# A change to a kernel

A Trainium2 kernel in raw Bass. Each change is traced through the code before it is run; then its result is given, and at the end why.

## The inputs

From the reference program:

~~~python
D_MODEL = 1024
BATCH = 1
SEQ = 256
DEPTH = 2
N_MIXERS = 2
D_FF = 2816
NORM_EPS = 1e-6
N_NORMS = 6
MACARON_WEIGHT = 0.5
GLA_HEADS = 4
GLA_DK = D_MODEL // 2
GLA_DV = D_MODEL
GLA_HK = GLA_DK // GLA_HEADS
GLA_HV = GLA_DV // GLA_HEADS
GLA_RANK = 16
GLA_GATE_NORMALIZER = 16.0
GLA_CHUNK = 64
GLA_IN = 2 * GLA_DK + 2 * GLA_DV + GLA_RANK
SSD_EXPAND = 2
SSD_DI = SSD_EXPAND * D_MODEL
SSD_HEADDIM = 64
SSD_HEADS = SSD_DI // SSD_HEADDIM
SSD_STATE = 128
SSD_GROUPS = 8
SSD_HPG = SSD_HEADS // SSD_GROUPS
SSD_CONV = 4
SSD_CHUNK = 64
SSD_CONV_DIM = SSD_DI + 2 * SSD_GROUPS * SSD_STATE
SSD_IN = SSD_DI + SSD_CONV_DIM + SSD_HEADS
kernel_name = 'hybrid_gla_ssd_macaron_sandwich'
_drawn_inputs = setup_inputs
def setup_inputs(seed: int = 0) -> dict:
    key = jax.random.key(seed)
    ks = jax.random.split(key, 20)
    f32 = jnp.float32
    n_gla = (DEPTH + 1) // 2
    n_ssd = DEPTH // 2
    def nrm(k, shape, scale):
        return jax.random.normal(k, shape, f32) * scale
    x = nrm(ks[0], (BATCH, SEQ, D_MODEL), 1.0)
    ffn_w_gate = nrm(ks[1], (DEPTH, 2, D_MODEL, D_FF), D_MODEL ** -0.5)
    ffn_w_up = nrm(ks[2], (DEPTH, 2, D_MODEL, D_FF), D_MODEL ** -0.5)
    ffn_w_down = nrm(ks[3], (DEPTH, 2, D_FF, D_MODEL), D_FF ** -0.5)
    norm_gain = 1.0 + nrm(ks[4], (DEPTH, N_NORMS, D_MODEL), 0.05)
    gla_w_in = nrm(ks[5], (n_gla, D_MODEL, GLA_IN), D_MODEL ** -0.5)
    gla_w_gk2 = nrm(ks[6], (n_gla, GLA_RANK, GLA_DK), GLA_RANK ** -0.5)
    gla_b_gk = nrm(ks[7], (n_gla, GLA_DK), 0.1)
    gla_norm = 1.0 + nrm(ks[8], (n_gla, GLA_DV), 0.05)
    gla_w_out = nrm(ks[9], (n_gla, GLA_DV, D_MODEL), GLA_DV ** -0.5)
    ssd_w_in = nrm(ks[10], (n_ssd, D_MODEL, SSD_IN), D_MODEL ** -0.5)
    ssd_conv_w = nrm(ks[11], (n_ssd, SSD_CONV, SSD_CONV_DIM), SSD_CONV ** -0.5)
    ssd_conv_b = nrm(ks[12], (n_ssd, SSD_CONV_DIM), 0.05)
    dt0 = jnp.exp(jax.random.uniform(ks[13], (n_ssd, SSD_HEADS), f32, math.log(1e-3), math.log(0.1)))
    ssd_dt_bias = dt0 + jnp.log(-jnp.expm1(-dt0))
    ssd_A_log = jnp.log(jax.random.uniform(ks[14], (n_ssd, SSD_HEADS), f32, 1.0, 16.0))
    ssd_D = 1.0 + nrm(ks[15], (n_ssd, SSD_HEADS), 0.1)
    ssd_norm = 1.0 + nrm(ks[16], (n_ssd, SSD_DI), 0.05)
    ssd_w_out = nrm(ks[17], (n_ssd, SSD_DI, D_MODEL), SSD_DI ** -0.5)
    return {'x': x, 'ffn_w_gate': ffn_w_gate, 'ffn_w_up': ffn_w_up, 'ffn_w_down': ffn_w_down,
            'norm_gain': norm_gain, 'gla_w_in': gla_w_in, 'gla_w_gk2': gla_w_gk2, 'gla_b_gk': gla_b_gk,
            'gla_norm': gla_norm, 'gla_w_out': gla_w_out, 'ssd_w_in': ssd_w_in, 'ssd_conv_w': ssd_conv_w,
            'ssd_conv_b': ssd_conv_b, 'ssd_dt_bias': ssd_dt_bias, 'ssd_A_log': ssd_A_log, 'ssd_D': ssd_D,
            'ssd_norm': ssd_norm, 'ssd_w_out': ssd_w_out}
def setup_inputs(seed=0):
    import zlib
    import numpy as np
    out = dict(_drawn_inputs(seed))
    spreads = {}
    factors = {}
    for name, (base, spread) in spreads.items():
        noise = np.random.default_rng([zlib.crc32(name.encode()), seed]).standard_normal(out[name].shape)
        drawn = base * np.exp(spread * noise) if base else spread * noise
        out[name] = __import__('jax').numpy.asarray(drawn.astype(out[name].dtype))
    for name, factor in factors.items():
        out[name] = (out[name] * factor).astype(out[name].dtype)
    return out
~~~

## The kernel

This version passes the check below. Parts that the changes do not touch are left out, as marked.

~~~python
from contextlib import ExitStack
import concourse.bass as bass
from concourse import mybir
ALU = mybir.AluOpType
ACT = mybir.ActivationFunctionType
F32 = mybir.dt.float32
F32R = mybir.dt.float32r
I32 = mybir.dt.int32
P = 128
T = 256
NT = T // P
D = 1024
KD = D // P
D_FF = 2816
UW = 256
# ... lines 16 to 18 left out
CH = 64
HPG = 4
HD = 64
GLA_H = 4
GLA_RANK = 16
SSD_G = 8
SSD_H = 32
DI = 2048
CONV = 4
MAGIC = float(0x5F3759DF)
SLOT_P1, SLOT_P2, SLOT_P3, SLOT_O = 0, 1, 2, 3
# ... lines 30 to 38 stand in the diff
def uses_in(kind, slot):
    if kind == "ffn":
        return (0, 0, NF - NF // 2, NF // 2)[slot]
    first = (-1, -1, 0, 0)[slot] if kind in PAIRED else 0
# ... lines 43 to 75 left out
class Links:
    def __init__(self, eng, sem):
        self.eng, self.sem, self.base, self.k = eng, sem, 0, 0
    def __call__(self, ins):
        self.start(ins)
        self.wait()
    def start(self, ins):
        self.k += 1
        ins.then_inc(self.sem, 1)
    def wait(self):
        self.eng.wait_ge(self.sem, self.base + self.k)
    def body(self, i, start, per):
        self.before = self.base + self.k
        self.base, self.k = i * per + (self.before - start * per), 0
    def after(self, n, per):
        assert self.k == per, (self.k, per)
        self.base, self.k = self.before + n * per, 0
def trunk(nc, x, ffn_w_gate, ffn_w_up, ffn_w_down, norm_gain, gla_w_in, gla_w_gk2, gla_b_gk,
          gla_norm, gla_w_out, ssd_w_in, ssd_conv_w, ssd_conv_b, ssd_dt_bias, ssd_A_log, ssd_D,
          ssd_norm, ssd_w_out, out):
    with ExitStack() as ctx:
        def sb(name, shape, dt=F32):
            return ctx.enter_context(nc.sbuf_tensor(name, shape, dt))
        def sem(name):
            return ctx.enter_context(nc.semaphore(name))
        raw = sb("raw", [P, 4, UNIT])
        ws = sb("ws", [P, 4, 2, UNIT], F32R)
# ... lines 103 to 109 stand in the diff
        feat = sb("feat", [P, 4, CONV - 1 + T])
        ca = sb("ca", [P, 4, T])
        fm = sb("fm", [P, 4, T])
# ... lines 113 to 119 stand in the diff
        yn = sb("yn", [P, NT, 256])
        dtw = sb("dtw", [P, KD, SSD_H])
# ... lines 122 to 129 stand in the diff
        xtok = scr[:, 0, 0:512].rearrange("p (t n) -> p t n", t=NT)
        st = scr[:, 0, 512:1280].rearrange("p (c n) -> p c n", c=3)
        bcb = scr[:, 0, 1280:1664]
        prow = zs[:, 0, 0:2 * P].rearrange("p (a n) -> p a n", a=2)
        lrw = exps[:, 0:KD * GLA_RANK].rearrange("p (k n) -> p k n", k=KD)
# ... lines 135 to 140 stand in the diff
        sm = sb("sm", [P, 48])
        ps = ctx.enter_context(nc.psum_tensor("ps", [P, 8, 512], F32))
        grow = zf[0:12 * KD, 0, 0:P]
        JUNK = scr[:, 1, 0:D]
        NORMED = scr[:, 0, :].rearrange("p (t d) -> p t d", t=NT)
        EPS_COL = {1.0: sm[:, 30:31], 0.5: sm[:, 31:32]}
        DUMMY = sm[:, 29:30]
        SS = [[sm[:, 2 * t + n:2 * t + n + 1] for n in range(2)] for t in range(NT)]
        SP, E0, ROOT, ROOTP, ME0, MH, RPOST, TMP, MHP, RPRE, TMPP = (
# ... lines 150 to 157 stand in the diff
        hi_done = [sem(f"hi_done{s}") for s in range(4)]
        lo_done = [sem(f"lo_done{s}") for s in range(4)]
# ... lines 160 to 179 left out
        r_row, lr_scaled, r_squared = sem("r_row"), sem("lr_scaled"), sem("r_squared")
# ... lines 181 to 187 stand in the diff
        e_mm, e_out, w_done = sem("e_mm"), sem("e_out"), sem("w_done")
        upd_mm, state_done = sem("upd_mm"), sem("state_done")
        in_mm, off_mm = sem("in_mm"), sem("off_mm")
        y_done, y_sq, y_out, yn_done = sem("y_done"), sem("y_sq"), sem("y_out"), sem("yn_done")
# ... lines 192 to 197 left out
        def _(sp):
            def at(value):
                return value if isinstance(value, int) else sp.snap(value)
            def cols(w, col, n=UW):
                return w.rearrange("(k p) n -> p k n", p=P)[:, :, bass.ds(col, n)]
            def load_cols(slot, w, col, count):
                dst = raw[:, slot, :].rearrange("p (k n) -> p k n", k=KD)
# ... lines 205 to 207 left out
                for h in (1, 0):
                    ks = slice(h * KD // 2, (h + 1) * KD // 2)
                    sp.dma_start(dst[:, ks, :], src[:, ks, :]).then_inc(loaded[slot], 16)
            def load_two(slot, w, col0, col1, count):
                dst = raw[:, slot, :].rearrange("p (k c n) -> p k c n", k=KD, c=2)
# ... lines 213 to 217 left out
            def load_rows(slot, w, row, count):
                dst = raw[:, slot, :].rearrange("p (j n) -> p j n", j=2)
# ... lines 220 to 224 left out
            def quarter(w, slot, q):
                dst = raw[:, slot, :].rearrange("p (k n) -> p k n", k=KD)
# ... lines 227 to 331 left out
        def _(pool):
            step = Links(pool, consts)
            step(pool.memset(ident[:, :], 0.0))
            step(pool.affine_select(out=ident[:, :], in_=ident[:, :], compare_op=ALU.not_equal, fill=1.0, base=0,
                                    pattern=[[-1, P]], channel_multiplier=1))
# ... lines 337 to 343 left out
            rows = "(t c) -> t c"
            for dst, src in (
# ... lines 346 to 355 left out
                    (dtw[:, :, :], ssd_w_in[0].rearrange("(k p) n -> p k n", p=P)[:, :, 6144:6144 + SSD_H])):
                pool.dma_start(dst, src).then_inc(params_in, 16)
# ... lines 358 to 371 stand in the diff
                if not scan:
                    return
                G = groups_before("ssd")
                hs = bass.ds((g - 1) * HPG, HPG)
                def heads(ap, n):
                    return ap.rearrange("p t (h o) -> p t h o", o=1).broadcast_to([P, n, HPG, HD])
# ... lines 378 to 384 stand in the diff
                if not (isinstance(g, int) and g == 1):
                    pool.wait_ge(y_out, 2 * (g - 1 + G))
                for t in range(NT):
                    pool.tensor_tensor(out=by_head(dx)[:, t], in0=by_head(xtok)[:, t],
                                       in1=hb[:, 1, hs].rearrange("p (h o) -> p h o", o=1).broadcast_to([P, HPG, HD]),
                                       op=ALU.mult).then_inc(tok_mul, 1)
            for b in range(NPH):
                if b > 0:
# ... lines 393 to 407 stand in the diff
            def hi(slot, count):
# ... lines 409 to 411 left out
                act.activation(ws[:, slot, 0, :], raw[:, slot, :], ACT.Copy).then_inc(hi_done[slot], 1)
            def tiles_out(slot, count, banks, outs, done, scales=(1.0, 1.0)):
                for c in range(2):
                    act.wait_ge(tile_mm[slot], count * 2 + c + 1)
                    act.activation(outs[c], ps[:, banks + c, 0:T], ACT.Copy, scale=scales[c]).then_inc(done, 1)
            def post_square(b, t, n):
                if n == 0:
                    act.wait_ge(y_half, NT * (b - 1) + t + 1)
                else:
                    act.wait_ge(tile_mm[SLOT_P3], 2 * used_before(b, SLOT_P3) - 1 + t)
                act.activation(JUNK[:, n * 512:(n + 1) * 512], ps[:, 2 * t + n, :], ACT.Square,
                               accum_out=SS[t][n]).then_inc(sq_post, 1)
                if n == 0:
                    w = weight_of(b - 1)
                    act.wait_ge(sq_post, 4 * (b - 1) + 2 * t + 1)
                    act.activation(E0[t], SS[t][0], ACT.Identity, scale=1.0 / (D * w ** 2),
                                   bias=EPS_COL[w]).then_inc(sq_eps, 1)
# ... lines 429 to 563 left out
            def gla_start(ph, n0):
                unit = gate_units_before(ph)
                def pair_out(t):
                    act.wait_ge(gu_mm, unit * 2 + t + 1)
                    act.wait_ge(r_done, NT * ph + t + 1)
                    act.activation(zf[:, t, :], ps[:, t, 0:UW], ACT.Copy, scale=RPRE[t]).then_inc(p2_out, 1)
                    act.wait_ge(r_squared, 1)
                    act.activation(vs[:, t, :], ps[:, t, UW:2 * UW], ACT.Copy, scale=R2[:, t:t + 1]).then_inc(p3_out, 1)
# ... lines 572 to 574 left out
                act.activation(lrT, ps[0:GLA_RANK, C, 0:T], ACT.Copy).then_inc(small_out, 1)
# ... lines 576 to 580 left out
                act.activation(et, et, ACT.Exp, scale=-1.0).then_inc(gla_act, 1)
                tiles_out(SLOT_P3, n0[SLOT_P3], 2, [ca[:, c, :] for c in range(2)], p1_out)
                act.wait_ge(gla_act, 1)
                act.activation(et, et, ACT.Ln, bias=1.0).then_inc(gla_act, 1)
# ... lines 585 to 587 left out
                act.activation(exps[:, 2048:3072], b16, ACT.Exp, scale=nrm).then_inc(gla_act, 1)
                act.activation(edl[:, 0, 0:16], b16.rearrange("p (n i) -> p n i", i=CH)[:, :, CH - 1], ACT.Exp,
                               scale=nrm).then_inc(gla_act, 1)
                act.wait_ge(gla_dve, 4)
                act.activation(exps[:, 0:1024], dm, ACT.Exp, scale=nrm).then_inc(gla_act, 1)
# ... lines 593 to 598 stand in the diff
                act.activation(dtT, ps[0:SSD_H, C, 0:T], ACT.Copy).then_inc(small_out, 1)
# ... lines 600 to 618 stand in the diff
                    tile = c if c < 2 else 8 * c
                    act.activation(fm[:, c, :], ca[:, c, :], ACT.Silu, bias=pcol[:, 1, tile:tile + 1]).then_inc(feat_done, 1)
                tiles_out(SLOT_P3, n0[SLOT_P3], C, [zf[:, t, :] for t in range(2)], p3_out)
            def mixer(ph, kind, n):
# ... lines 623 to 626 left out
                def body(g, proj, scan, outp):
                    if not scan and not outp:
                        return
                    first = isinstance(g, int) and g == 1
                    if scan:
                        if not first:
                            if ssd:
                                act.wait_ge(y_done, g - 1)
                            else:
                                act.wait_ge(y_out, 2 * (g - 1 + G))
                        act.wait_ge(p3_out if ssd else p2_out, 2 * (g - 1 + G) + 2)
# ... lines 638 to 651 left out
                    if scan:
                        act.wait_ge(tok_T, g - 1 + G + 1)
                        if ssd:
                            if not first:
                                act.wait_ge(tok_mul, 4 * (g - 1))
                            act.activation(xtok[:, :, :].rearrange("p t n -> p (t n)"), ps[:, E, :],
                                           ACT.Copy).then_inc(tok_out, 1)
                        else:
                            act.activation(xw[:, :, 0:P], ps[:, E, 0:2 * P].rearrange("p (t n) -> p t n", t=2),
                                           ACT.Copy).then_inc(tok_out, 1)
# ... lines 662 to 666 left out
                    if scan and ssd:
                        act.wait_ge(e_mm, g - 1 + G + 1)
                        act.activation(bcb[:, :], ps[:, C, 0:384], ACT.Copy).then_inc(e_out, 1)
                    if scan and not proj:
                        transposed(A)
                    if isinstance(g, int) and g == n - 1:
                        for q in range(NQ):
                            gate_up_hi(gate_units_before(ph + 1), q, ph + 1)
# ... lines 675 to 680 stand in the diff
                        act.activation(fm[:, c, :], ca[:, c, :], ACT.Silu,
                                       bias=pcol[:, 1, bass.ds(tile, 1)]).then_inc(feat_done, 1)
# ... lines 683 to 689 left out
                    if scan:
                        act.wait_ge(off_mm, g - 1 + G + 1)
# ... lines 692 to 718 left out
        def _(dve):
# ... lines 720 to 938 left out
            def convolution(g, c0):
                for k in range(CONV):
                    for j in range(2):
# ... lines 942 to 944 left out
                        if k == 0:
                            ins = dve.tensor_scalar(ca[:, c, :], src, tap, None, ALU.mult)
                        else:
                            dve.wait_ge(conv_step, 16 * g + (4 * c0 + 2 * k + j - 1))
                            ins = dve.scalar_tensor_tensor(out=ca[:, c, :], in0=src, scalar=tap, in1=ca[:, c, :],
                                                           op0=ALU.mult, op1=ALU.add)
                        ins.then_inc(conv_step, 1)
            def ssd_start(n0):
# ... lines 953 to 958 left out
                dve.scalar_tensor_tensor(out=v[TB], in0=v[TA], scalar=-1.0, in1=v[TA], op0=ALU.mult, op1=ALU.max).then_inc(ssd_dve, 1)
                e, den, s, s2, q = v[TB], v[DT], v[CS], v[CSL], v[WST]
                dve.wait_ge(ssd_act, 2)
# ... lines 962 to 968 left out
                step(dve.scalar_tensor_tensor(out=q, in0=q, scalar=1.0, in1=s, op0=ALU.add, op1=ALU.mult))
                step(dve.tensor_scalar(v[TA], v[TA], 0.0, None, ALU.max))
                step(dve.scalar_tensor_tensor(out=v[DT], in0=q, scalar=2.0, in1=v[TA], op0=ALU.mult, op1=ALU.add))
                dve.scalar_tensor_tensor(out=v[DA], in0=v[DT], scalar=-1.0, in1=over_t(hb[:, 0, :]), op0=ALU.mult,
# ... lines 973 to 997 stand in the diff
                lo(SLOT_P2, n0[SLOT_P2] + 1)
            def mixer(ph, kind, n):
                G = groups_before(kind)
# ... lines 1001 to 1003 left out
                def by_head(ap):
                    return ap.rearrange("p (h d) -> p h d", h=HPG)
                def heads(ap, rows=P):
                    return ap.rearrange("p (h d) -> p h d", d=1).broadcast_to([rows, HPG, HD])
                def body(g, proj, scan, outp):
                    if not scan and not outp:
                        return
                    first = isinstance(g, int) and g == 1
                    c0 = g * 2 + 2 * G
                    def transposed(bank):
                        par = 0 if scan else 1
                        for j in range(2):
                            dve.wait_ge(yT_hi, 2 * (g - 2 + G) + 2)
                            dve.scalar_tensor_tensor(out=hT[:, par, j, 1, :], in0=ps[:, bank, j * T:(j + 1) * T],
                                                     scalar=pcol[:, 1, bass.ds(2 * g + (gain0 - 4 + j), 1)],
                                                     in1=hT[:, par, j, 0, :].bitcast(F32), op0=ALU.mult,
                                                     op1=ALU.subtract).then_inc(yT_lo, 1)
                    if outp and (proj or not scan):
                        transposed(C)
                    if proj:
                        if ssd:
                            dve.wait_ge(p1_out, c0 + 2)
                            dve.wait_ge(feat_done, 4 * (g + G))
# ... lines 1027 to 1046 stand in the diff
                    if isinstance(g, int) and g == n - 1:
                        for q in range(2):
                            gate_up_lo(gate_units_before(ph + 1), q)
                    elif proj:
# ... lines 1051 to 1071 stand in the diff
                            convolution(g, 2)
                        else:
                            decayed(g, c0, (1, 3, 0))
                    if scan:
                        if not first:
                            dve.wait_ge(yT_mm, g - 1 + G)
                        if ssd:
                            dve.wait_ge(tok_mul, 4 * g)
                            dve.wait_ge(in_mm, g)
                            y_all = yn[:, :, :].rearrange("p t n -> p (t n)")
# ... lines 1082 to 1096 stand in the diff
                            dve.wait_ge(zs_done, g - 1 + G + 1)
                            for t in range(NT):
                                dve.wait_ge(y_sq, 2 * (g - 1 + G) + t + 1)
                                dve.tensor_tensor(yn[:, t, :], ps[:, A + t, 0:256], zs[:, t, :], ALU.mult).then_inc(y_out, 1)
# ... lines 1101 to 1109 left out
                    if scan:
# ... lines 1111 to 1122 left out
                        for t in range(NT):
                            dve.tensor_scalar(yn[:, t, :], yn[:, t, :], y[:, t:t + 1], None, ALU.mult).then_inc(yn_done, 1)
# ... lines 1125 to 1136 left out
            dve.wait_ge(consts, CONST_EPS)
            boundary(0)
            dve.wait_ge(consts, CONST_ALL)
            for ph, (kind, layer, which) in enumerate(PHASES):
                if kind == "ffn":
                    ffn(ph)
                elif kind == "gla":
                    gla_start(ph, first_use(ph))
                    dve.wait_ge(gla_act, 7)
# ... lines 1146 to 1152 stand in the diff
        def _(pe):
            def gate_up(k, t, bank):
                for a, b in ((0, 0), (0, 1), (1, 0)):
                    mm = pe.matmul(ps[:, bank + t, :].rearrange("p (s n) -> p s n", s=2), xT[:, k, a, t * P:(t + 1) * P],
# ... lines 1157 to 1166 left out
            def down_half(slot, par, t, n, first=False, last=False):
                for j in range(2):
                    for a, b in ((0, 0), (0, 1), (1, 0)):
                        off = j * D + n * 512
                        mm = pe.matmul(ps[:, 2 * t + n, :], hT[:, par, j, a, t * P:(t + 1) * P], ws[:, slot, b, off:off + 512],
                                       start=(first and j + a + b == 0), stop=(last and j == 1 and a == 1),
                                       skip_group_check=True)
# ... lines 1174 to 1217 left out
            def split(slot, count):
                pe.wait_ge(lo_done[slot], count + 1)
# ... lines 1220 to 1331 left out
            def ssd_start(ph, n0):
# ... lines 1333 to 1338 left out
                for t in range(NT):
                    mm = pe.transpose(ps[:, E, t * SSD_H:(t + 1) * SSD_H], dtT[:, t * P:(t + 1) * P], ident[0:SSD_H, 0:SSD_H])
                mm.then_inc(dt_T, 1)
                split(SLOT_P1, n0[SLOT_P1])
                feature_tiles(SLOT_P1, A)
# ... lines 1344 to 1377 stand in the diff
                ssd = kind == "ssd"
                def body(g, proj, scan, outp):
                    if not scan and not outp:
                        return
                    first = isinstance(g, int) and g == 1
                    last = not proj and not scan
                    c0 = g * 2 + 2 * G
                    if proj:
                        split(SLOT_P1, g + n0[SLOT_P1])
                        if scan and not first:
                            pe.wait_ge(y_out, c0 - 2)
                        if scan:
                            pe.wait_ge(p2_out, c0)
# ... lines 1391 to 1432 left out
                    if scan:
                        if outp and proj:
# ... lines 1435 to 1447 stand in the diff
                        add_output(g - 2)
# ... lines 1449 to 1454 left out
                    if scan:
# ... lines 1456 to 1458 left out
                        if not ssd:
                            pe.wait_ge(w_done, 2 * (g - 1 + G) + 2)
                        if ssd:
# ... lines 1462 to 1474 stand in the diff
                            pe.wait_ge(yT_lo, 2 * (g - 2 + G) + 2)
# ... lines 1476 to 1504 stand in the diff
                zeros = zr[:, :].rearrange("p (o n) -> p o n", o=1).broadcast_to([P, 4, P])
                for _ in range(count):
                    pe.matmul(ps[:, 0, :].rearrange("p (o n) -> p o n", o=4), zr[:, :], zeros, start=True, stop=True,
                              skip_group_check=True)
            pe.wait_ge(consts, CONST_IDENT + 1)
            warm(5)
            pe.wait_ge(grow_in, 16)
            pe.transpose(ps[:, 3, 0:12 * KD], grow, ident[0:12 * KD, 0:12 * KD]).then_inc(gains_T, 1)
# ... lines 1513 to 1529 left out
def kernel(**inputs):
# ... lines 1531 to 1537 stand in the diff
        arrays[f"in_{name}"] = a
        args.append(nc.dram_tensor(f"in_{name}", a.shape, mybir.dt.from_np(a.dtype), kind="ExternalInput").ap())
    args.append(nc.dram_tensor("out_y", (1, T, D), F32, kind="ExternalOutput").ap())
# ... lines 1541 to 1543 left out
~~~

## The check

Each version is built for the chip and then run in the instruction-level simulator with its race detector on. The run must end, and the outputs must be finite and agree with the reference within bounds. A version can fail by a data race, a semaphore race, a deadlock, NaN or inf, wrong values, a read of memory that it has not written, or a refusal by the build. The simulator fills memory that was never written with NaN and refuses most reads of bytes that still belong to an earlier tile.

## Change 1, to the kernel above

~~~diff
--- before.py
+++ after.py
@@ -30,9 +30,11 @@
 SLOT_DOWN = 2, 3
 NQ = 4
 QW = UNIT // NQ
-CONST_IDENT, CONST_EPS, CONST_ALL = 2, 5, 18
+CONST_IDENT, CONST_EPS, CONST_ALL = 2, 5, 12
 SSD_WEIGHTS = 4
-SSD_STEPS, GLA_STEPS = 19, 15
+SSD_STEPS, GLA_STEPS = 16, 15
+DECAYS_FIRST = 4
+GROUP_COLS = HPG * T
 PHASES = [("ffn", 0, 0), ("gla", 0, 0), ("ffn", 0, 1), ("ffn", 1, 0), ("ssd", 0, 0), ("ffn", 1, 1)]
 NPH = len(PHASES)
 PAIRED = ("gla",)
@@ -103,7 +105,7 @@
         xres = sb("xres", [P, NT, D])
         xT = sb("xT", [P, KD, 2, T], F32R)
         hT = sb("hT", [P, 2, 2, 2, T], F32R)
-        exps = sb("exps", [P, 4096])
+        exps = sb("exps", [P, SSD_G * GROUP_COLS])
         scr = sb("scr", [P, 2, 2048])
         gpost = sb("gpost", [P, D])
         gcol = sb("gcol", [P, 12 * KD])
@@ -113,7 +115,7 @@
         xdt = sb("xdt", [P, NT, 256])
         xw = sb("xw", [P, NT, 256])
         dx = sb("dx", [P, NT, 256])
-        wm = sb("wm", [P, NT, HPG, CH])
+        wm = sb("wm", [P, NT, HPG, P])
         zf = sb("zf", [P, NT, 256])
         zs = sb("zs", [P, NT, 256])
         vs = sb("vs", [P, NT, 256])
@@ -122,8 +124,7 @@
         sw = sb("sw", [P, KD, 2, SSD_H], F32R)
         ident = sb("ident", [P, P])
         tri = sb("tri", [P, P])
-        blk = sb("blk", [P, P])
-        half = sb("half", [P, 2, P])
+        ones = sb("ones", [P, P])
         mask = sb("mask", [P, CH])
         zr = sb("zr", [P, P], F32R)
         pcol = sb("pcol", [P, 2, P])
@@ -135,6 +136,8 @@
         wgk = xdt[0:GLA_RANK, :, :].rearrange("p t n -> p (t n)")
         lrT = dx[0:GLA_RANK, 0, :]
         dtT = xw[0:SSD_H, 0, :]
+        csT = dx[0:SSD_H, 0, :]
+        cs_rows = nc.dram_tensor("cs_rows", (SSD_H, T), F32, kind="Internal").ap()
         hb = sb("hb", [P, 3, SSD_H])
         dtv = sb("dtv", [P, 8, NT, SSD_H])
         edl = sb("edl", [P, 4, SSD_H])
@@ -150,8 +153,8 @@
             [sm[:, o + t:o + t + 1] for t in range(NT)] for o in (4, 6, 10, 12, 32, 34, 36, 38, 40, 42, 44))
         R, R2 = sm[:, 42:44], sm[:, 46:48]
         GAINED = scr[:, 1, D:2 * D], scr[:, 0, D:2 * D]
-        R_ROWS = scr[:, 0, :], exps[:, 2048:4096]
         DT, DA, CS, CSL, WST, CDEC, TA, TB = range(8)
+        NEG = DA
         A, B, C, E = 4, 5, 6, 7
         GG0, GS0, GB0 = 32, 40, 56
         loaded = [sem(f"loaded{s}") for s in range(4)]
@@ -181,7 +184,9 @@
         small_hi, small_lo, small_mm, small_out, dt_T = (sem(n) for n in (
             "small_hi", "small_lo", "small_mm", "small_out", "dt_T"))
         gla_mm, gla_dve, gla_act = sem("gla_mm"), sem("gla_dve"), sem("gla_act")
-        ssd_mm, ssd_dve, ssd_act, ssd_r = sem("ssd_mm"), sem("ssd_dve"), sem("ssd_act"), sem("ssd_r")
+        ssd_mm, ssd_dve, ssd_act = sem("ssd_mm"), sem("ssd_dve"), sem("ssd_act")
+        cs_copied, cs_stored, decay_done = sem("cs_copied"), sem("cs_stored"), sem("decay_done")
+        cs_loaded = [sem(f"cs_loaded{g}") for g in range(SSD_G)]
         p1_out, p2_out, p3_out = sem("p1_out"), sem("p2_out"), sem("p3_out")
         conv_step, feat_done = sem("conv_step"), sem("feat_done")
         tok_T, tok_out, tok_mul = sem("tok_T"), sem("tok_out"), sem("tok_mul")
@@ -358,14 +363,10 @@
             step(pool.memset(tri[:, :], 1.0))
             step(pool.affine_select(out=tri[:, :], in_=tri[:, :], compare_op=ALU.is_ge, fill=0.0, base=0,
                                     pattern=[[1, P]], channel_multiplier=-1))
-            step(pool.memset(tri[0:CH, CH:P], 0.0))
-            step(pool.memset(blk[:, :], 0.0))
-            step(pool.memset(half[:, :, :], 0.0))
+            step(pool.memset(ones[:, :], 1.0))
             for c in range(2):
                 r = slice(c * CH, (c + 1) * CH)
                 step(pool.tensor_copy(mask[r, :], tri[r, r]))
-                step(pool.memset(blk[r, r], 1.0))
-                step(pool.memset(half[r, c, :], 1.0))
             step(pool.memset(feat[:, :, 0:CONV - 1], 0.0))
             assert step.k == CONST_ALL
             def side_products(g, proj, scan, outp):
@@ -378,7 +379,8 @@
                 def by_head(buf):
                     return buf[:, :, :].rearrange("p t (h d) -> p t h d", h=HPG)
                 pool.wait_ge(tok_out, g - 1 + G + 1)
-                pool.tensor_tensor(out=by_head(xw), in0=by_head(xtok), in1=heads(dtv[:, WST, :, hs], NT),
+                pool.tensor_tensor(out=by_head(xw)[:, 0], in0=by_head(xtok)[:, 0],
+                                   in1=dtv[:, WST, 0, hs].rearrange("p (h o) -> p h o", o=1).broadcast_to([P, HPG, HD]),
                                    op=ALU.mult).then_inc(tok_mul, 1)
                 pool.tensor_tensor(out=by_head(xdt), in0=by_head(xtok), in1=heads(dtv[:, DT, :, hs], NT),
                                    op=ALU.mult).then_inc(tok_mul, 1)
@@ -393,15 +395,12 @@
                     pool.wait_ge(post_read, 4 * b)
                     pool.dma_start(gpost[:, :], gain_row(2 * b + 1)).then_inc(gpost_in, 16)
                 if PHASES[b][0] == "ssd":
-                    pool.wait_ge(ssd_dve, 2)
-                    for t in range(NT):
-                        pool.tensor_tensor(
-                            out=R_ROWS[t].rearrange("p (h i) -> p h i", i=CH),
-                            in0=dtv[:, DA, t, :].rearrange("p (h i) -> p h i", i=1).broadcast_to([P, SSD_H, CH]),
-                            in1=mask[:, :].rearrange("p (h i) -> p h i", h=1).broadcast_to([P, SSD_H, CH]),
-                            op=ALU.mult).then_inc(ssd_r, 1)
+                    pool.wait_ge(cs_stored, 16)
+                    for g in range(SSD_G):
+                        rows = cs_rows[g * HPG:(g + 1) * HPG, :].rearrange("(o h) t -> o h t", o=1).broadcast_to([P, HPG, T])
+                        cols = exps[:, g * GROUP_COLS:(g + 1) * GROUP_COLS].rearrange("p (h t) -> p h t", h=HPG)
+                        pool.dma_start(cols, rows).then_inc(cs_loaded[g], 16)
                     pool.wait_ge(ssd_dve, SSD_WEIGHTS)
-                    pool.wait_ge(ssd_mm, 5)
                     pipeline(pool, SSD_G, side_products)
         @block.scalar
         def _(act):
@@ -593,6 +592,14 @@
                 act.activation(exps[:, 1024:2048], dm, ACT.Exp, scale=-nrm).then_inc(gla_act, 1)
                 act.wait_ge(gla_dve, 5)
                 act.activation(exps[:, 3072:4096], de, ACT.Exp, scale=nrm).then_inc(gla_act, 1)
+            def decays(g):
+                act.wait_ge(cs_loaded[g], 16)
+                for h in range(HPG):
+                    for t in range(NT):
+                        o = g * GROUP_COLS + h * T + t * P
+                        ins = act.activation(exps[:, o:o + P], exps[:, o:o + P], ACT.Exp,
+                                             bias=dtv[:, NEG, t, g * HPG + h:g * HPG + h + 1])
+                ins.then_inc(decay_done, 1)
             def ssd_start(n0):
                 act.activation(hb[:, 0, :], hb[:, 0, :], ACT.Exp).then_inc(ssd_act, 1)
                 act.wait_ge(small_mm, 2)
@@ -600,19 +607,20 @@
                 act.wait_ge(ssd_dve, 1)
                 act.activation(dtv[:, TB, :, :], dtv[:, TB, :, :], ACT.Exp, scale=-1.0).then_inc(ssd_act, 1)
                 tiles_out(SLOT_P1, n0[SLOT_P1], A, [feat[:, c, CONV - 1:] for c in range(2)], p1_out)
+                act.wait_ge(ssd_mm, 1)
+                act.activation(csT, ps[0:SSD_H, E, 0:T], ACT.Copy).then_inc(cs_copied, 1)
+                act.wait_ge(cs_copied, 1)
+                act.dma_start(cs_rows, csT).then_inc(cs_stored, 16)
                 hi(SLOT_P3, n0[SLOT_P3])
                 act.wait_ge(ssd_dve, 3)
-                act.activation(dtv[:, CDEC, :, :], dtv[:, CS, :, :], ACT.Exp).then_inc(ssd_act, 1)
-                act.activation(dtv[:, TB, :, :], dtv[:, TA, :, :], ACT.Exp).then_inc(ssd_act, 1)
-                act.activation(edl[:, :, :], edl[:, :, :], ACT.Exp).then_inc(ssd_act, 1)
+                act.activation(dtv[:, CDEC, 1, :], dtv[:, CS, 1, :], ACT.Exp).then_inc(ssd_act, 1)
+                act.activation(dtv[:, TB, 0, :], dtv[:, TA, 0, :], ACT.Exp).then_inc(ssd_act, 1)
                 tiles_out(SLOT_P2, n0[SLOT_P2], A, [feat[:, 2 + c, CONV - 1:] for c in range(2)], p2_out)
-                for k in range(4):
-                    act.wait_ge(ssd_dve, SSD_WEIGHTS + k + 1)
-                    act.activation(exps[:, k * 1024:(k + 1) * 1024], scr[:, 1, (k % 2) * 1024:(k % 2 + 1) * 1024],
-                                   ACT.Exp).then_inc(ssd_act, 1)
-                    if k == 0:
+                for g in range(DECAYS_FIRST):
+                    decays(g)
+                    if g == 0:
                         hi(SLOT_P1, n0[SLOT_P1] + 1)
-                    if k == 3:
+                    if g == 2:
                         hi(SLOT_P2, n0[SLOT_P2] + 1)
                 for c in range(4):
                     act.wait_ge(conv_step, 16 if c > 1 else 8)
@@ -675,6 +683,9 @@
                     elif proj:
                         hi(SLOT_P1, g + n0[SLOT_P1] + 1)
                         hi(SLOT_P2, g + n0[SLOT_P2] + 1)
+                    if ssd and first:
+                        for late in range(DECAYS_FIRST, SSD_G):
+                            decays(late)
                     def feature(c):
                         act.wait_ge(conv_step, 16 * g + (16 if c > 1 else 8))
                         tile = 2 * g + c if c < 2 else g + 8 * c
@@ -973,25 +984,14 @@
                                          op1=ALU.mult).then_inc(ssd_dve, 1)
                 lo(SLOT_P3, n0[SLOT_P3])
                 dve.wait_ge(ssd_mm, 1)
-                step(dve.tensor_copy(dtv[:, CS:CSL + 1, :, :].rearrange("p a t h -> p (a t h)"), ps[:, C, 0:128]))
-                step(dve.tensor_copy(edl[:, :, :].rearrange("p c h -> p (c h)"), ps[:, C, 128:256]))
-                dve.tensor_tensor(v[TA], v[CSL], v[CS], ALU.subtract).then_inc(ssd_dve, 1)
+                step(dve.tensor_copy(dtv[:, CS:CSL + 1, :, :].rearrange("p a t h -> p (a t h)")[:, 0:96], ps[:, C, 0:96]))
+                step(dve.tensor_scalar(v[NEG], v[CS], -1.0, None, ALU.mult))
+                dve.tensor_tensor(dtv[:, TA, 0, :], dtv[:, CSL, 0, :], dtv[:, CS, 0, :], ALU.subtract).then_inc(ssd_dve, 1)
                 G = groups_before("ssd")
                 dve.wait_ge(p1_out, 2 * G + 2)
                 convolution(0, 0)
-                dve.wait_ge(ssd_act, 5)
-                dve.tensor_tensor(v[WST], v[TB], v[DT], ALU.mult).then_inc(ssd_dve, 1)
-                for k in range(4):
-                    t, h = k // 2, k % 2
-                    seg = scr[:, 1, h * 1024:(h + 1) * 1024].rearrange("p (h i) -> p h i", i=CH)
-                    bank = A if h else C
-                    dve.wait_ge(ssd_mm, 2 + k)
-                    if t:
-                        dve.wait_ge(ssd_act, 6 + h)
-                    step(dve.tensor_tensor(seg, ps[:, bank:bank + 2, :].rearrange("p b (h i) -> p (b h) i", i=CH),
-                                           dtv[:, CS, t, h * 16:(h + 1) * 16].rearrange("p (h i) -> p h i", i=1).broadcast_to([P, 16, CH]),
-                                           ALU.subtract))
-                    dve.tensor_scalar(seg, seg, 0.0, None, ALU.min).then_inc(ssd_dve, 1)
+                dve.wait_ge(ssd_act, 4)
+                dve.tensor_tensor(dtv[:, WST, 0, :], dtv[:, TB, 0, :], dtv[:, DT, 0, :], ALU.mult).then_inc(ssd_dve, 1)
                 lo(SLOT_P1, n0[SLOT_P1] + 1)
                 dve.wait_ge(p2_out, 2 * G + 2)
                 convolution(0, 2)
@@ -1027,20 +1027,24 @@
                             convolution(g, 0)
                         lo(SLOT_P3, g + n0[SLOT_P3])
                     if scan:
-                        mk = mask[:, :].rearrange("p (t i) -> p t i", t=1).broadcast_to([P, NT, CH])
                         if ssd:
                             dve.wait_ge(e_out, g)
-                            cb = bcb[:, 256:384].rearrange("p (t i) -> p t i", t=2)
-                            step(dve.tensor_tensor(cb, cb, mk, ALU.mult))
+                            cb = bcb[:, P:3 * P].rearrange("p (t i) -> p t i", t=2)
+                            step(dve.tensor_tensor(cb, cb, tri[:, :].rearrange("p (t i) -> p t i", t=1).broadcast_to([P, NT, P]),
+                                                   ALU.mult))
+                            dve.wait_ge(decay_done, g)
+                            decay = exps[:, bass.ds(g * GROUP_COLS - GROUP_COLS, GROUP_COLS)].rearrange("p (h t i) -> p h t i", h=HPG, t=NT)
                             for t in range(NT):
-                                dve.tensor_tensor(
-                                    wm[:, t, :, :],
-                                    exps[:, bass.ds(g * HPG * CH + (t * 2048 - HPG * CH), HPG * CH)].rearrange("p (h i) -> p h i", h=HPG),
-                                    cb[:, t, :].rearrange("p (h i) -> p h i", h=1).broadcast_to([P, HPG, CH]),
-                                    ALU.mult).then_inc(w_done, 1)
+                                dve.scalar_tensor_tensor(
+                                    out=wm[:, t, :, :], in0=decay[:, :, t, :], scalar=1.0,
+                                    in1=cb[:, t, :].rearrange("p (h i) -> p h i", h=1).broadcast_to([P, HPG, P]),
+                                    op0=ALU.min, op1=ALU.mult).then_inc(w_done, 1)
+                            dve.wait_ge(upd_mm, 2 * G + g)
+                            dve.tensor_copy(st[:, 0, :], ps[:, E, 0:256]).then_inc(state_done, 1)
                         else:
+                            mk = mask[:, :].rearrange("p (t i) -> p t i", t=1).broadcast_to([P, NT, CH])
                             dve.wait_ge(e_mm, g - 1 + G + 1)
-                            dve.tensor_tensor(wm[:, :, 0, :], ps[:, C, 0:P].rearrange("p (t i) -> p t i", t=2), mk,
+                            dve.tensor_tensor(wm[:, :, 0, 0:CH], ps[:, C, 0:P].rearrange("p (t i) -> p t i", t=2), mk,
                                               ALU.mult).then_inc(w_done, 2)
                     if scan and not proj:
                         transposed(A)
@@ -1051,21 +1055,16 @@
                         lo(SLOT_P1, g + n0[SLOT_P1] + 1)
                     if scan:
                         bank = [(E, 0), (C, 0), (E, 256)]
-                        for c in range(3):
+                        for c in range(0 if ssd else 3):
                             dve.wait_ge(upd_mm, 2 * (g - 1 + G) + (1 if c == 0 else 2))
                             new = ps[:, bank[c][0], bank[c][1]:bank[c][1] + 256]
                             if c == 0:
                                 dve.tensor_copy(st[:, 0, :], new).then_inc(state_done, 1)
                                 continue
                             dve.wait_ge(state_done, 3 * (g - 1 + G) + c)
-                            if ssd:
-                                step(dve.tensor_tensor(by_head(st[:, c, :]), by_head(st[:, c - 1, :]),
-                                                       heads(edl[:, c, bass.ds((g - 1) * HPG, HPG)]), ALU.mult))
-                                dve.tensor_tensor(st[:, c, :], st[:, c, :], new, ALU.add).then_inc(state_done, 1)
-                            else:
-                                dve.scalar_tensor_tensor(out=st[:, c, :], in0=st[:, c - 1, :],
-                                                         scalar=edl[:, 0, bass.ds(4 * g + (c - 4), 1)], in1=new,
-                                                         op0=ALU.mult, op1=ALU.add).then_inc(state_done, 1)
+                            dve.scalar_tensor_tensor(out=st[:, c, :], in0=st[:, c - 1, :],
+                                                     scalar=edl[:, 0, bass.ds(4 * g + (c - 4), 1)], in1=new,
+                                                     op0=ALU.mult, op1=ALU.add).then_inc(state_done, 1)
                     if proj:
                         if ssd:
                             dve.wait_ge(p2_out, c0 + 2)
@@ -1082,15 +1081,10 @@
                             hs = bass.ds((g - 1) * HPG, HPG)
                             step(dve.tensor_tensor(y_all, ps[:, A, :], dx[:, :, :].rearrange("p t n -> p (t n)"), ALU.add))
                             dve.wait_ge(off_mm, g - 1 + G + 1)
-                            for t in range(NT):
-                                r = slice(CH, P) if t == 0 else slice(0, P)
-                                dve.tensor_tensor(by_head(vs[r, t, :]), by_head(ps[r, B, t * 256:(t + 1) * 256]),
-                                                  heads(dtv[r, CDEC, t, hs], r.stop - r.start), ALU.mult).then_inc(y_out, 1)
-                            for t in range(NT):
-                                r = slice(CH, P) if t == 0 else slice(0, P)
-                                dve.wait_ge(y_out, 2 * (g - 1 + G) + t + 1)
-                                step.start(dve.tensor_tensor(yn[r, t, :], yn[r, t, :], vs[r, t, :], ALU.add))
-                            step.wait()
+                            dve.tensor_tensor(by_head(vs[:, 1, :]), by_head(ps[:, B, 0:256]), heads(dtv[:, CDEC, 1, hs]),
+                                              ALU.mult).then_inc(y_out, 2)
+                            dve.wait_ge(y_out, 2 * (g - 1 + G) + 2)
+                            step(dve.tensor_tensor(yn[:, 1, :], yn[:, 1, :], vs[:, 1, :], ALU.add))
                             dve.wait_ge(zs_done, g - 1 + G + 1)
                             dve.tensor_tensor(y_all, y_all, zs[:, :, :].rearrange("p t n -> p (t n)"), ALU.mult).then_inc(y_done, 1)
                         else:
@@ -1146,7 +1140,6 @@
                     mixer(ph, kind, GLA_H)
                 else:
                     ssd_start(first_use(ph))
-                    dve.wait_ge(ssd_act, 9)
                     mixer(ph, kind, SSD_G)
                 boundary(ph + 1)
         @block.tensor
@@ -1344,34 +1337,18 @@
                 pe.wait_ge(consts, CONST_ALL)
                 pe.wait_ge(ssd_dve, 2)
                 for t in range(NT):
-                    rhs = dtv[:, DA, t, :]
-                    for o, lhs in ((0, tri[:, :]), (64, blk[:, :])):
-                        pe.matmul(ps[:, C, o + t * 32:o + (t + 1) * 32], lhs, rhs, start=True, stop=True, skip_group_check=True)
-                    for c in range(2):
-                        o = 128 + (2 * t + c) * 32
-                        mm = pe.matmul(ps[:, C, o:o + 32], half[:, c, :], rhs, start=True, stop=True, skip_group_check=True)
+                    pe.matmul(ps[0:SSD_H, E, t * P:(t + 1) * P], dtv[:, DA, t, :], tri[:, :], start=True, stop=True,
+                              skip_group_check=True)
+                for o, lhs, t in ((0, tri[:, :], 0), (32, tri[:, :], 1), (64, ones[:, :], 0)):
+                    mm = pe.matmul(ps[:, C, o:o + 32], lhs, dtv[:, DA, t, :], start=True, stop=True, skip_group_check=True)
                 mm.then_inc(ssd_mm, 1)
                 split(SLOT_P2, n0[SLOT_P2])
                 pe.wait_ge(p1_out, 2 * G + 2)
                 feature_tiles(SLOT_P2, A)
+                split(SLOT_P3, n0[SLOT_P3])
                 pe.wait_ge(ssd_dve, 3)
-                for k in range(4):
-                    t, h = k // 2, k % 2
-                    if h == 0:
-                        pe.wait_ge(ssd_r, t + 1)
-                    if k == 1:
-                        pe.wait_ge(p2_out, 2 * G + 2)
-                    if t:
-                        pe.wait_ge(ssd_dve, SSD_WEIGHTS + h + 1)
-                    for b in range(2):
-                        mm = pe.matmul(ps[:, (A if h else C) + b, :], blk[:, :],
-                                       R_ROWS[t][:, (2 * h + b) * 512:(2 * h + b + 1) * 512], start=True, stop=True,
-                                       skip_group_check=True)
-                    mm.then_inc(ssd_mm, 1)
-                split(SLOT_P3, n0[SLOT_P3])
-                pe.wait_ge(ssd_dve, SSD_WEIGHTS + 3)
+                pe.wait_ge(cs_copied, 1)
                 token_tiles(SLOT_P3, C)
-                pe.wait_ge(ssd_dve, SSD_WEIGHTS + 4)
             def mixer(ph, kind, n):
                 G = groups_before(kind)
                 n0 = first_use(ph)
@@ -1435,13 +1412,15 @@
                             pe.wait_ge(yT_lo, 2 * (g - 2 + G) + 2)
                         pe.wait_ge(feat_done, 4 * (g - 1 + G) + 4)
                         if ssd:
+                            pe.transpose(ps[:, C, 0:P], fm[:, 2, 0:P], ident[:, :])
                             for t in range(NT):
-                                pe.transpose(ps[:, C, t * P:(t + 1) * P], fm[:, 2, t * P:(t + 1) * P], ident[:, :])
-                        for c in range(4):
-                            i, o = slice(c * CH, (c + 1) * CH), (256 if ssd else 0) + (c // 2) * CH
-                            kv, q = (2, 3) if ssd else (1, 0)
+                                i = slice(t * P, (t + 1) * P)
+                                mm = pe.matmul(ps[:, C, P + t * P:2 * P + t * P], fm[:, 2, i], fm[:, 3, i], start=True,
+                                               stop=True, skip_group_check=True)
+                        for c in range(0 if ssd else 4):
+                            i, o = slice(c * CH, (c + 1) * CH), (c // 2) * CH
                             r = slice((c % 2) * CH, (c % 2 + 1) * CH)
-                            mm = pe.matmul(ps[r, C, o:o + CH], fm[:, kv, i], fm[:, q, i], start=True, stop=True,
+                            mm = pe.matmul(ps[r, C, o:o + CH], fm[:, 1, i], fm[:, 0, i], start=True, stop=True,
                                            skip_group_check=True)
                         mm.then_inc(e_mm, 1)
                     if outp and proj:
@@ -1462,13 +1441,14 @@
                             pe.wait_ge(tok_mul, 4 * (g - 1) + 2)
                         if proj:
                             pe.wait_ge(p2_out, c0 + 2)
-                        for c, (bank, o) in ((0, (E, 0)), (2, (E, 256)), (1, (C, 0))):
+                        if ssd:
+                            pe.matmul(ps[:, E, 0:256], bcb[:, 0:P], xw[:, 0, :], start=True, stop=True,
+                                      skip_group_check=True).then_inc(upd_mm, 1)
+                            pe.wait_ge(w_done, 2 * (g - 1 + G) + 2)
+                        for c, (bank, o) in () if ssd else ((0, (E, 0)), (2, (E, 256)), (1, (C, 0))):
                             r, t = slice((c % 2) * CH, (c % 2 + 1) * CH), c // 2
-                            keys = bcb[r, t * P:(t + 1) * P] if ssd else xw[r, t, 0:P]
-                            vals = xw[r, t, :] if ssd else vs[r, t, :]
-                            if ssd and c == 1:
-                                pe.wait_ge(w_done, 2 * (g - 1 + G) + 2)
-                            mm = pe.matmul(ps[:, bank, o:o + 256], keys, vals, start=True, stop=True, skip_group_check=True)
+                            mm = pe.matmul(ps[:, bank, o:o + 256], xw[r, t, 0:P], vs[r, t, :], start=True, stop=True,
+                                           skip_group_check=True)
                             if c:
                                 mm.then_inc(upd_mm, 1)
                         if not proj:
@@ -1476,29 +1456,30 @@
                         if ssd:
                             for t in range(NT):
                                 for h in range(HPG):
-                                    for c in range(2):
-                                        r, o = slice(c * CH, (c + 1) * CH), t * 256 + h * HD
-                                        mm = pe.matmul(ps[r, A, o:o + HD], wm[r, t, h, :], xdt[r, t, h * HD:(h + 1) * HD],
-                                                       start=True, stop=True, skip_group_check=True)
+                                    o = t * 256 + h * HD
+                                    mm = pe.matmul(ps[:, A, o:o + HD], wm[:, t, h, :], xdt[:, t, h * HD:(h + 1) * HD],
+                                                   start=True, stop=True, skip_group_check=True)
                             mm.then_inc(in_mm, 1)
+                            pe.wait_ge(state_done, 3 * G + g)
+                            pe.matmul(ps[:, B, 0:256], fm[:, 3, P:2 * P], st[:, 0, :], start=True, stop=True,
+                                      skip_group_check=True).then_inc(off_mm, 1)
                         else:
                             for c in range(4):
                                 r, t = slice((c % 2) * CH, (c % 2 + 1) * CH), c // 2
-                                pe.matmul(ps[r, A + t, 0:256], wm[r, t, 0, :], vs[r, t, :], start=True, stop=(c == 0),
+                                pe.matmul(ps[r, A + t, 0:256], wm[r, t, 0, 0:CH], vs[r, t, :], start=True, stop=(c == 0),
                                           skip_group_check=True)
-                        for c in range(1, 4):
-                            pe.wait_ge(state_done, 3 * (g - 1 + G) + c)
-                            r, t = slice((c % 2) * CH, (c % 2 + 1) * CH), c // 2
-                            dst = ps[r, B, t * 256:(t + 1) * 256] if ssd else ps[r, A + t, 0:256]
-                            mm = pe.matmul(dst, fm[:, 3 if ssd else 2, c * CH:(c + 1) * CH], st[:, c - 1, :], start=ssd,
-                                           stop=True, skip_group_check=True)
-                        mm.then_inc(off_mm, 1)
+                            for c in range(1, 4):
+                                pe.wait_ge(state_done, 3 * (g - 1 + G) + c)
+                                r, t = slice((c % 2) * CH, (c % 2 + 1) * CH), c // 2
+                                mm = pe.matmul(ps[r, A + t, 0:256], fm[:, 2, c * CH:(c + 1) * CH], st[:, c - 1, :], start=False,
+                                               stop=True, skip_group_check=True)
+                            mm.then_inc(off_mm, 1)
                     if scan and not proj:
                         add_output(n - 2, (0,))
                     if proj:
                         split(SLOT_P3, g + n0[SLOT_P3])
                         if scan:
-                            pe.wait_ge(state_done, 3 * (g - 1 + G) + 3)
+                            pe.wait_ge(state_done, 3 * G + g if ssd else 3 * (g - 1 + G) + 3)
                         token_tiles(SLOT_P3, C)
                 pipeline(pe, n, body)
             def warm(count):
@@ -1531,7 +1512,7 @@
     import numpy as np
     import concourse.bacc as bacc
     from concourse.bass_utils import run_bass_kernel_spmd
-    nc = bacc.Bacc("TRN2", target_bir_lowering=False, num_devices=1)
+    nc = bacc.Bacc("TRN2", target_bir_lowering=False, num_devices=1, dynamic_dma_scratch_size=4096)
     arrays, args = {}, []
     for name in _INS:
         a = np.ascontiguousarray(inputs[name])
~~~

### Trace

1. Inventory, in diff order.
 - Constants: `CONST_ALL` 12, `SSD_STEPS` 16, `DECAYS_FIRST` 4, `GROUP_COLS` 1024.
 - Buffers: `exps` becomes 8192 columns, `wm` becomes [P,2,4,128], `ones` replaces `blk` and `half`. `csT` (in `dx`) and DRAM `cs_rows` are new.
 - Names: `NEG = DA`, and `R_ROWS` is gone.
 - Semaphores: `ssd_r` is gone; `cs_copied`, `cs_stored`, `decay_done` and `cs_loaded[8]` are new.
 - Pool: full `tri`, `xw` for t=0 only, eight broadcast DMAs.
 - ACT: `decays`, the `csT` copy and store, smaller exps.
 - DVE: 96-column copy, `NEG`, one state copy, mask by `tri`, min after exp, shorter output.
 - PE: cumulative sums in E and C, 128-token products, one update, one off product.
 - Build: `dynamic_dma_scratch_size=4096`.

2. Constants. The old pool list had the `tri` corner, `blk`, `half` and 2×3 in the loop, 9 steps. The new one has `ones` and 2×1, 3 steps. 18-6=12, so the assert holds. The scan body loses two state steps and one of the two `step.start` calls: 19-3=16.

3. Space. UNIT is 8×256=2048 by the views.
 - `raw` 32768 + `ws` 65536 + `xres` 8192 + `xT` 16384 + `hT` 8192 = 131072.
 - `exps` 32768, `scr` 16384, `gpost` 4096, `gcol` 384: 184704.
 - `feat` 4144, `ca` and `fm` 8192: 197040.
 - `xdt`, `xw`, `dx` 6144, `wm` 4096, `zf`, `zs`, `vs` 6144, `yn` 2048, `dtw` 1024: 216496.
 - `sw` 2048, `ident`, `tri`, `ones` 1536, `mask` 256, `zr` 512, `pcol` 1024: 221872.
 - `hb` 384, `dtv` 2048, `edl` 512, `sm` 192: 225008.

 The Trainium skill's SBUF page gives 224 KiB active with the descriptor scratch taken out of it: 229376-4096=225280. That leaves at most 272 bytes, and small padding fits.

4. Does full `tri` break GLA? `mask` copies only the diagonal blocks `tri[r, r]`, which are unchanged. GLA's cumulative sum lies in left-out lines. PE's printed `pe.wait_ge(consts, CONST_ALL)` stands in `ssd_start`, a later phase, which suggests that PE first needs those constants there. Nothing printed has GLA reading `tri`.

5. Startup sums. `ps[0:32, E, t*128..]` gets DA[t] transposed times `tri`, the running sum per head. C 0:32 and 32:64 get CS for t=0 and 1, and 64:96 gets CSL for t=0. DVE copies exactly 96 columns into CS0, CS1, CSL0. `NEG` overwrites DA after `ssd_mm`≥1. That increment is on the last matmul, and the tensor-engine page says matmuls complete in program order, so DA has been read.

6. Startup banks. E formerly held the dt transposes; `ssd_dve`≥2 comes after their reader. `token_tiles(SLOT_P3, C)` rewrites C and E. `ssd_dve`≥3 closes the DVE read of C, and `cs_copied`≥1 closes ACT's read of E. `feature_tiles(SLOT_P2, A)` is held by `p1_out`. PE's removed `ssd_r` and `ssd_dve` waits guarded `R_ROWS` and DVE's PSUM reads for `seg`, which no longer exist.

7. DRAM trip. `csT` is copied and waited for on `cs_copied`, then stored with +16. Pool waits `cs_stored`≥16 before it loads. Each load has its own semaphore, and ACT waits for the full 16. `dx` is overwritten by pool only after that `cs_stored` wait. `exps` had GLA readers, all before `ssd_dve` 2 in DVE order.

8. Startup counts. `ssd_act`: 1, 2, CDEC 3, TB 4; DVE waits 4. `ssd_dve`: 1, 2, 3, then WST 4 = `SSD_WEIGHTS`. Could ACT's `ssd_mm` wait ahead of `hi(SLOT_P3)` form a cycle? PE issues that increment before `split(SLOT_P3)`, and DVE reaches `ssd_dve` 2 before `lo(SLOT_P3)`. No cycle.

9. `decays`. g=0,h=0,t=0 covers columns 0..127; g=7,h=3,t=1 starts at 7168+768+128=8064 and ends at 8192. The bias is -CS of token j on the partition, giving exp(cs_i-cs_j). `NEG` is stepped before `ssd_dve` 3, which ACT waited for. Only the eighth activation increments. The tensor-engine page calls ACT strict FIFO, so DVE's wait covers the other seven. Groups 4..7 run in body g=1 and need only pool's earlier loads.

10. Overflow. For i<j the exponent is positive. A reaches 16 and dt0 reaches 0.1, so 127 tokens can pass 88 and give +inf in `exps`. DVE then does `op0=ALU.min` with 1.0 and `op1=ALU.mult` by `cb`, zeroed there by `tri`. min(inf,1)·0=0, so no NaN arises. For i≥j the value is at most about 1, and the clamp changes only rounding. The stated check asks for finite outputs; an inf confined to `exps` meets that unless intermediate values are examined too. This is the open risk.

11. Body, g=1. The transpose fills C 0:128 and the products fill 128:384; `bcb` copies 384 columns. `cb` is `bcb[:, 128:384]`, indexed [j,t,i], and `tri` keeps i≥j. The update takes `bcb[:, 0:P]` with `xw[:, 0, :]`: state [n,256] after tokens 0..127. The off product takes C of tokens 128..255, scaled by CDEC1=exp(CS1). There is no earlier state, so the mathematics is complete.

12. Body counts. `upd_mm` ends GLA at 2G and then rises by 1: 2G+g, for g=1, 5 and 8. `state_done` likewise gives 3G+g. `tok_mul` is still 1+1+2=4 per group. `y_out` gets +2 at once, and its printed waits use even totals. `w_done` keeps 2.

13. DVE now waits `upd_mm` before `transposed(A)` and `lo(SLOT_P1)`. Does PE need either before the update? PE waits `tok_mul` and `p2_out` first. Group g's P2 weights were split earlier (`lo(SLOT_P2, n0[SLOT_P2] + 1)` serves g=1). At g=8 PE's `yT_lo` wait follows the update, so DVE passes. ACT's placement of the P2 outputs is in left-out lines; nothing printed closes a loop.

14. Reuse. `st[:, 0]` at g+1 follows the group-g `off_mm` wait on DVE. E is rewritten only after `state_done` 3G+g. `wm` is rewritten after `in_mm`≥g. B is read before `y_out`, which PE waits for before its next feature tiles.

15. Weighing. Counts, space, banks and algebra close on printed lines. The riskiest new access is DVE's read of possibly infinite `exps`, closed by the min with 1.0 before the multiply. The forecast is a pass, with an intermediate-inf complaint as the main alternative and GLA's hidden use of `tri` second.

Verdict before the run: it passes the check (chance of passing: 71 in 100).

### Result

The version produced NaN or inf.

~~~text
NonfiniteError: dt.float32@exps_set+1792:[[8192, 128], [1, 128]]_acted has 1007 nonfinite elements, 6.146240234375%
~~~

## Trying a fix

Step 10 found this fault. Offset 1792 of `exps` is g=1, h=3, t=0, and 1007 of the 128×128 outputs there are nonfinite. The check examines each activation's output, so the exponent needs its bound before `Exp`; DVE can cap the loaded rows at CS.

~~~diff
--- before.py
+++ after.py
@@ -594,5 +594,5 @@
                 act.activation(exps[:, 3072:4096], de, ACT.Exp, scale=nrm).then_inc(gla_act, 1)
             def decays(g):
-                act.wait_ge(cs_loaded[g], 16)
+                act.wait_ge(ssd_dve, SSD_WEIGHTS + NT * (g + 1))
                 for h in range(HPG):
                     for t in range(NT):
@@ -993,4 +993,11 @@
                 dve.wait_ge(ssd_act, 4)
                 dve.tensor_tensor(dtv[:, WST, 0, :], dtv[:, TB, 0, :], dtv[:, DT, 0, :], ALU.mult).then_inc(ssd_dve, 1)
+                for g in range(SSD_G):
+                    dve.wait_ge(cs_loaded[g], 16)
+                    rows = exps[:, g * GROUP_COLS:(g + 1) * GROUP_COLS].rearrange("p (h t) -> p h t", h=HPG)
+                    for t in range(NT):
+                        part = rows[:, :, t * P:(t + 1) * P]
+                        own = dtv[:, CS, t, g * HPG:(g + 1) * HPG].rearrange("p (h i) -> p h i", i=1).broadcast_to([P, HPG, P])
+                        dve.tensor_tensor(part, part, own, ALU.min).then_inc(ssd_dve, 1)
                 lo(SLOT_P1, n0[SLOT_P1] + 1)
                 dve.wait_ge(p2_out, 2 * G + 2)
~~~

With min(cs_i, cs_j) as input and -cs_j as bias, every exponent is at most 0, so `Exp` stays within 1; pairs with i≥j keep their value up to rounding. `ssd_dve` runs from 4 to 20 and ACT waits for 6 to 20. The loads depend on nothing DVE does later, so no cycle arises. The main risk is a fault the overflow hid, such as the single `decay_done` increment per group or a left-out line. Chance of passing: 72 in 100.

The patched version passed the check.

The run confirms that bounding the exponent cures the overflow and that one `decay_done` increment per group is accepted; the patched version was not run on a chip. All sixteen caps stand before `lo(SLOT_P1, n0[SLOT_P1] + 1)` and `convolution(0, 2)`, so DVE waits there for all eight loads. The later `op0=ALU.min` with 1.0 is now redundant up to rounding; its removal was not tested.

## Why change 1 failed

Under this check an exponent has to be bounded for masked pairs too, so that `Exp` stays finite, because the activation's result is tested when it is written. The rule comes from the message and the check's "NaN or inf"; DVE's `op0=ALU.min` and the `tri` product come later.

Before the change, `dve.tensor_scalar(seg, seg, 0.0, None, ALU.min)` kept every exponent at or below 0 ahead of `ACT.Exp`.

On a chip the code would clamp the infinity to 1 and multiply it by a masked 0, while entries with i>=j stay at most about 1. By that arithmetic only the checker objects; not run.

The trace in hindsight. Step 10 found the overflow and then let it through: "The stated check asks for finite outputs; an inf confined to `exps` meets that unless intermediate values are examined too." That was assumed. The check also lists "NaN or inf" as a failure of its own, without limiting it to the outputs. Step 15 then took the min as closing the access, though it runs after the write that is tested.

Step 10's "can pass 88" was right: 127 × 1.6 is about 203. The other doubt, full `tri` in GLA, is no fault in evidence: the patched version keeps it and passes.

To carry over. When a change moves a clamp or causal mask from before an exp to after it, bound the exponent over the masked entries as well. Under a checker that tests intermediate results, a later min or zero product does not excuse an infinity.
